# A change to a kernel

A Trainium2 kernel in raw Bass. Each change is traced through the code before it is run; then its result is given, and at the end why.

## The inputs

From the reference program:

~~~python
D_MODEL = 1024
BATCH = 1
SEQ = 256
DEPTH = 2
CHUNK = 64
N_META = 16
N_PAD = CHUNK - N_META
N_MIXERS = 2
RMS_EPS = 1e-6
L2_EPS = 1e-6
GDN_QK_HEADS = 8
GDN_V_HEADS = 16
GDN_HEAD_DIM = 128
GDN_CONV = 4
GDN_KEY_DIM = GDN_QK_HEADS * GDN_HEAD_DIM
GDN_VAL_DIM = GDN_V_HEADS * GDN_HEAD_DIM
GDN_QKV_DIM = 2 * GDN_KEY_DIM + GDN_VAL_DIM
GDN_IN = GDN_QKV_DIM + GDN_VAL_DIM + 2 * GDN_V_HEADS
ML_HEADS = 4
ML_QK_DIM = 128
ML_V_DIM = 256
ML_GATE_CAP = 15.0
ML_QK_TOT = ML_HEADS * ML_QK_DIM
ML_V_TOT = ML_HEADS * ML_V_DIM
ML_IN = 2 * ML_QK_TOT + 2 * ML_V_TOT + 2 * ML_HEADS
FFN_DIM = 2816
FFN_CONV = 3
N_GDN_LAYERS = (DEPTH + 1) // 2
N_ML_LAYERS = DEPTH // 2
CONV_WIDTH = 512
CONV_K = 3
SWA_HEADS = 8
SWA_KV_HEADS = 2
SWA_HEAD_DIM = 64
WINDOW = 128
SWA_BLOCK = 128
GLA_HEADS = 4
GLA_DK = 64
GLA_DV = 128
GLA_GATE_RANK = 16
GLA_GATE_TAU = 16.0
GLA_CHUNK = 64
MLA_HEADS = 4
MLA_Q_RANK = 256
MLA_KV_RANK = 128
MLA_NOPE = 64
MLA_ROPE = 32
MLA_V = 128
MLA_BLOCK = 128
def setup_inputs(seed=0):
    out = dict(first_inputs(seed))
    for name, value in second_inputs(seed + 1).items():
        if name != "x":
            out[name + "_2"] = value
    return out
def setup_inputs(seed=0):
    import zlib
    import numpy as np
    out = dict(_drawn_inputs(seed))
    spreads = {}
    factors = {'ev_sinks_2': 8.0,
     'od_gla_w_gate_2': 3.784,
     'od_gla_b_gate_2': 8.0,
     'od_gla_norm_g_2': 8.0,
     'od_mla_q_norm_g_2': 8.0,
     'od_mla_kv_norm_g_2': 8.0}
    for name, (base, spread) in spreads.items():
        noise = np.random.default_rng([zlib.crc32(name.encode()), seed]).standard_normal(out[name].shape)
        drawn = base * np.exp(spread * noise) if base else spread * noise
        out[name] = __import__('jax').numpy.asarray(drawn.astype(out[name].dtype))
    for name, factor in factors.items():
        out[name] = (out[name] * factor).astype(out[name].dtype)
    return out
~~~

## The kernel

This version passes the check below. Parts that the changes do not touch are left out, as marked.

~~~python
from contextlib import ExitStack
import numpy as np
import concourse.bass as bass
from concourse import mybir
from concourse.alu_op_type import AluOpType as ALU
F32 = mybir.dt.float32
F32R = mybir.dt.float32r
ACT = mybir.ActivationFunctionType
AX = mybir.AxisListType.X
P = 128
D = 1024
KC = D // P
N_META, SEQ = 16, 256
T1 = N_META + SEQ
T2 = SEQ
# ... lines 16 to 18 left out
GK, GV, GD = 8, 16, 128
# ... lines 20 to 36 left out
AHEAD = 3
# ... lines 38 to 93 left out
PHASES = [("gdn_in", "tiles", 48), ("gdn_out", "wide", 16), ("up0", "tiles", 44), ("down0", "wide", 22),
          ("ml_in", "tiles", 25), ("ml_out", "wide", 8), ("up1", "tiles", 44), ("down1", "wide", 22),
          ("ev_in", "tiles", 18), ("ev_out", "wide", 8), ("up2", "tiles", 44), ("down2", "wide", 22),
          ("od_in", "tiles", 17), ("od_out", "wide", 8), ("up3", "tiles", 44), ("down3", "wide", 22)]
FIRST_BLOCK, _n = {}, 0
for _name, _kind, _count in PHASES:
    FIRST_BLOCK[_name] = _n
    _n += _count
NBLOCKS = _n
COUNT = {n: c for n, _, c in PHASES}
def constants():
# ... lines 105 to 129 left out
    ang = (np.arange(T2, dtype=np.float32)[:, None] * freq[None]).T
# ... lines 131 to 142 left out
def lay_out(a):
# ... lines 144 to 148 left out
    def ffn(gate, up, down):
        both = np.stack([gate.reshape(D, FC, P), up.reshape(D, FC, P)], 2).reshape(D, 2 * f)
# ... lines 151 to 155 left out
    both = np.stack([values.reshape(D, 4, P), inputs.reshape(D, 4, P)], 2).reshape(D, 1024)
# ... lines 157 to 160 left out
    none = np.zeros((D, 48), np.float32)
# ... lines 162 to 164 left out
    mlg = np.zeros((D, P), np.float32)
# ... lines 166 to 181 left out
    def rows(v):
        return v.reshape(-1, P).T
    put("norm_w", rows(a["norm_w"].reshape(8, D)))
# ... lines 185 to 196 left out
    for name in ("ln_mix", "ln_ffn"):
        put(name, rows(np.stack([a[name + "_g_2"], a[name + "_b_2"]], 1).reshape(4, D)))
# ... lines 199 to 214 left out
    hs = np.concatenate([a["meta_tokens"], a["x"][0]], 0).T.reshape(KC, P, T1).transpose(1, 0, 2)
# ... lines 216 to 219 left out
def build(nc, stream, params, consts, mla, hs_in, out, table):
# ... lines 221 to 238 left out
    rs, rsr = shared("rs", [P, 2, T1], "rsr", [P, 2, T1])
# ... lines 240 to 253 left out
    def cn(name, rows=P, lo=0, cols=None):
# ... lines 255 to 263 left out
    block_used = sem("block_used")
# ... lines 265 to 283 left out
                sp.dma_start(raw[:, s, :], stream[(r + 1) * SLOTS + s]).then_inc(block_loaded[s], 16)
        for n in range(rounds * SLOTS, NBLOCKS):
            sp.wait_ge(block_split, n - SLOTS + 1)
            sp.dma_start(raw[:, n % SLOTS, :], stream[n]).then_inc(block_loaded[n % SLOTS], 16)
    def split_hi(act, n, i=0):
        s = n % SLOTS
        act.wait_ge(block_loaded[s], i * (16 * 8 // SLOTS) + 16 * (n // SLOTS + 1))
        if n >= SLOTS:
            act.wait_ge(block_used, i * 8 + (n - SLOTS + 1))
        nc.scalar.activation(whi[:, s, :], raw[:, s, :], ACT.Copy).then_inc(hi_split, 1)
    def split_lo(dve, n, i=0):
        s = n % SLOTS
        dve.wait_ge(hi_split, i * 8 + (n + 1))
# ... lines 297 to 302 stand in the diff
        if n >= 16:
            with engine.Fori(0, n // 8) as i:
                for j in range(8):
                    split(engine, b0 + j, i)
        for j in range(n // 8 * 8 if n >= 16 else 0, n):
            split(engine, b0 + j)
    def three(out_, slot, c, hi, lo, start, stop):
        w = slice(c * P, (c + 1) * P)
        nc.tensor.matmul(out_, whi[:, slot, w], hi, start=start, stop=False)
        nc.tensor.matmul(out_, whi[:, slot, w], lo, start=False, stop=False)
        return nc.tensor.matmul(out_, wlo[:, slot, w], hi, start=False, stop=stop)
    def pe_tiles(pe, phase, g0, name, count=None, meanwhile=lambda k: None):
        b0, n = FIRST_BLOCK[phase], count or COUNT[phase]
        T = width(phase)
        mm = nc.tensor.matmul
        for k in range(KC + 1):
            if k < KC:
                w = slice(k * P, (k + 1) * P)
                pe.wait_ge(*S("norm", "act").at(f"{name}_hi{k}"))
                for j in range(AHEAD):
# ... lines 323 to 326 left out
                    mm(o, whi[:, s, w], xs[:, k, 0:T], start=(k == 0), stop=False)
                    mm(o, wlo[:, s, w], xs[:, k, 0:T], start=False, stop=False)
            if k:
                meanwhile(k - 1)
                w = slice((k - 1) * P, k * P)
                pe.wait_ge(*S("norm", "dve").at(f"{name}_lo{k - 1}"))
                for j in range(AHEAD):
                    last = mm(rhs_out(g0 + j, phase), whi[:, (b0 + j) % SLOTS, w], xs[:, KC + k - 1, 0:T], start=False, stop=(k == KC))
                    if k == KC:
                        last.then_inc(block_used, 1)
        def tile(j, i=0):
# ... lines 338 to 340 left out
            for k in range(KC):
                last = three(rhs_out(g, phase), (b0 + j) % SLOTS, k, xs[:, k, 0:T], xs[:, KC + k, 0:T], k == 0, k == KC - 1)
            last.then_inc(block_used, 1)
        turns = (n - AHEAD) // 8
        if turns:
            with pe.Fori(0, turns) as i:
                for j in range(AHEAD, AHEAD + 8):
                    tile(j, i)
        for j in range(AHEAD + turns * 8, n):
            tile(j)
    def width(phase):
        if FIRST_BLOCK[phase] < FIRST_BLOCK["ev_in"]:
            return T1
        return TB if phase in ("up2", "od_in", "up3") else T2
    def rhs_out(g, phase):
        return bank[g % 8][:, 0:width(phase)]
    def wide_done(engine, phase, m):
        if m < 7:
            engine.wait_ge(*S("wide", "pe").at(f"{phase}_m{m}"))
        else:
            engine.wait_ge(block_used, used_after(phase))
    ML_HALF = 24
    def pe_wide(pe, phase, g0, ready, bank_ready=lambda pe, b: None):
# ... lines 364 to 388 stand in the diff
                rows(k)
    def pe_sum(pe, name, g, src, T):
        pe.wait_ge(bank_free, g + 1)
        for m in range(KC):
# ... lines 393 to 401 stand in the diff
        pe_sum(pe, name, g, lambda m: sq[:, m, :], T1)
    def pre_act(act, name, g, ready, meanwhile=lambda: None):
        for m in range(KC):
            ready(act, m)
            nc.scalar.activation(sq[:, m, :], hs[:, m, :], ACT.Square).then_inc(*S("norm", "act").mark(f"{name}_{m}"))
        meanwhile()
        act_scale(act, name, g, rs[:, 0, :], T1, D, eps_1)
        pre_act_hi(act, name)
    def pre_dve(dve, name, row):
        dve.wait_ge(*S("norm", "act").at(f"{name}_scale"))
        for m in range(KC):
            nc.vector.scalar_tensor_tensor(y[:, m, :], hs[:, m, :], pv("norm_w", row * KC + m), rs[:, 0, :],
                                           ALU.mult, ALU.mult).then_inc(*S("norm", "dve").mark(f"{name}_x{m}"))
# ... lines 415 to 426 left out
    def mix_dve(dve, name, src, n, ready):
        ready(dve)
        for k in range(n):
            T = src(k).shape[1]
            dve.wait_ge(*S("norm", "act").at(f"{name}_hi{k}"))
            nc.vector.tensor_tensor(hf[:, n + k, 0:T], src(k), hf[:, k, 0:T].bitcast(F32), ALU.subtract
# ... lines 433 to 438 left out
    def sums_pe(pe, name, src, g, parts, T):
        for m, first, last_one in parts:
# ... lines 441 to 444 left out
            last = nc.tensor.matmul(bank[g % 8][:, 0:T], ones, ap, start=first, stop=last_one)
# ... lines 446 to 455 left out
    def post_act(act, name, g, phase):
# ... lines 457 to 459 left out
        split_hi(act, used_after(phase) + AHEAD - 1)
        act.wait_ge(*S("norm", "pe").at(name))
        nc.scalar.activation(rs[:, 1, :], bank[g % 8][:, 0:T1], ACT.Ln, bias=eps_1, scale=1.0 / D).then_inc(*S("norm", "act").mark(f"{name}_ln"))
        act.wait_ge(*S("norm", "act").at(f"{name}_ln"))
        nc.scalar.activation(rs[:, 1, :], rs[:, 1, :], ACT.Exp, scale=-0.5).then_inc(*S("norm", "act").mark(f"{name}_scale"))
    def post_dve(dve, name, g, row, split):
# ... lines 466 to 475 left out
        for m in range(1, AHEAD + 2):
            scaled(m)
        split()
        for m in range(AHEAD + 2, KC):
# ... lines 480 to 483 left out
    def add_y(dve, name, m):
        v = S("norm", "dve")
        nc.vector.tensor_tensor(y[:, m, :], y[:, m, :], rs[:, 1, :], ALU.mult).then_inc(*v.mark(f"{name}_y{m}"))
        dve.wait_ge(*v.at(f"{name}_y{m}"))
        nc.vector.tensor_tensor(hs[:, m, :], hs[:, m, :], y[:, m, :], ALU.add).then_inc(*v.mark(f"{name}_h{m}"))
    def pair_sum(dve, name, m, T):
        v = S("norm", "dve")
        dve.wait_ge(*S("norm", "act").at(f"{name}_{m}"))
        nc.vector.tensor_tensor(sq[:, m, 0:T], sq[:, m - 1, 0:T], sq[:, m, 0:T], ALU.add).then_inc(*v.mark(f"{name}_pair{m}"))
    def pairs_in_wave(pe, name, g, T):
        def src(m):
            return "dve", f"{name}_pair{m}", sq[:, m, 0:T]
        def meanwhile(k):
            if k % 2 == 0 and k:
                sums_pe(pe, name, src, g, ((k - 1, k == 2, False),), T)
            if k == KC - 1:
                sums_pe(pe, name, src, g, ((KC - 1, False, True),), T)
        return meanwhile
    def next_dve(dve, post, name, row, phase):
        def lo(m):
            dve.wait_ge(*S("norm", "act").at(f"{name}_hi{m}"))
            nc.vector.scalar_tensor_tensor(xs[:, KC + m, :], hs[:, m, :], pv("norm_w", row * KC + m), xs[:, m, :].bitcast(F32),
                                           ALU.mult, ALU.subtract).then_inc(*S("norm", "dve").mark(f"{name}_lo{m}"))
        for m in range(KC):
            add_y(dve, post, m)
            if m:
                lo(m - 1)
            if m % 2 == 0 and m:
                pair_sum(dve, name, m - 1, T1)
# ... lines 513 to 518 stand in the diff
            nc.scalar.activation(xs[:, m, :], hs[:, m, :], ACT.Copy, scale=pv("norm_w", row * KC + m)).then_inc(*S("norm", "act").mark(f"{name}_hi{m}"))
# ... lines 520 to 526 stand in the diff
            nc.vector.tensor_tensor(xs[:, KC + m, 0:T2], X(m), xs[:, m, 0:T2].bitcast(F32), ALU.subtract
                                    ).then_inc(*S("norm", "dve").mark(f"{name}_lo{m}"))
        for m in range(KC):
            add_y(dve, post, m)
            if m:
                lo(m - 1)
        lo(KC - 1)
        split_lo(dve, fourth("ev_in"))
    def last_act(act, post, name):
        for m in range(KC):
            act.wait_ge(*S("norm", "dve").at(f"{post}_h{m}"))
            nc.scalar.activation(xs[:, m, 0:T2], X(m), ACT.Copy).then_inc(*S("norm", "act").mark(f"{name}_hi{m}"))
            if m == 4:
                split_hi(act, fourth("ev_in"))
# ... lines 541 to 563 left out
            i = loop.enter_context(engine.Fori(0, 5))
            if steps_:
                loop.enter_context(steps_.repeat(5))
            for j in range(4):
                pair(j, i, 0)
        for j in range(2):
            pair(j, None, 40)
    def ffn_tiles(f, g0, j, i, base):
        t = 2 * j + base
        if f < 2:
            lo = AT[f"ffn{f}"][0]
            W = par[:, lo:lo + 176].rearrange("p (t k) -> p t k", k=4)
            w = [W[:, i * 8 + (t + a) if i is not None else t + a, :] for a in range(2)]
# ... lines 577 to 596 stand in the diff
            else:
                for a in range(2):
                    wb = w_bias[:, 2 * j + a:2 * j + a + 1]
                    act.wait_ge(*v.at(f"u{f}_{base}_{j}{a}", i))
                    nc.scalar.activation(wb, tiles[a][0][:, T2:T2 + 1], ACT.Copy).then_inc(*st.mark(f"wb{f}_{base}_{j}{a}"))
# ... lines 602 to 608 stand in the diff
        T = T1 if f < 2 else T2
        dve.wait_ge(*S("norm", "act").at(f"pre{2 * f + 1}_scale" if f < 2 else f"ln{2 * f - 4}v_scale"))
        def pair(j, i, base):
            t, ii = base + 2 * j, 0 if i is None else i
            tiles = ffn_tiles(f, g0, j, i, base)
            def scaled(a):
                dve.wait_ge(block_used, ii * 8 + (b0 + t + a + 1))
# ... lines 616 to 628 stand in the diff
        pairs(dve, pair, st)
    def ffn_pool(pool, f, g0):
        st, T = S("ffn", "pool"), T1 if f < 2 else T2
        def pair(j, i, base):
            ii = 0 if i is None else i
            k = base // 2 + j
            h = cv[:, 2 * j + 1, 0:T]
            hi = hf[:, k if i is None else i * 4 + k, 0:T]
            lo = hf[:, FC + k if i is None else i * 4 + (FC + k), 0:T]
            if f < 2:
                pool.wait_ge(*S("ffn", "act").at(f"silu{f}_{base}_{j}", i))
                nc.gpsimd.tensor_tensor(h, cv[:, 2 * j, 0:T], h, ALU.mult).then_inc(*st.mark(f"h{f}_{base}_{j}"))
                pool.wait_ge(*st.at(f"h{f}_{base}_{j}", i))
            else:
                pool.wait_ge(bank_free, ii * 8 + (8 + g0 + base + 2 * j + 2))
            nc.gpsimd.tensor_copy(hi, h).then_inc(*st.mark(f"hi{f}_{base}_{j}"))
# ... lines 645 to 653 left out
    for name, n in (("pre0", 1), ("gdn_g", 1), ("gdn_in", 32), ("gdn_out", 8), ("post0", 1), ("pre1", 1), ("up0", 44), ("down0", 8),
                    ("post1", 1), ("pre2", 1), ("ml_in", 13), ("ml_out", 8), ("post2", 1), ("pre3", 1), ("up1", 44),
                    ("down1", 8), ("post3", 1),
                    ("ev_in", 6), ("ev_out", 8), ("lm0", 1), ("lv0", 1), ("up2", 44), ("down2", 8), ("lm1", 1), ("lv1", 1),
                    ("od_in", 17), ("od_out", 8), ("lm2", 1), ("lv2", 1), ("up3", 44), ("down3", 8), ("lm3", 1), ("lv3", 1)):
        G[name] = _g
        _g += n
    def used_after(phase):
        return FIRST_BLOCK[phase] + COUNT[phase]
# ... lines 663 to 711 left out
    def gates_pe(pe, name, g, cols, base, width, T, rhs, ready):
        w = pv(base, 0, KC * width).rearrange("p (k n) -> p k n", k=KC)
        for n, (lo, m) in enumerate(cols):
            pe.wait_ge(bank_free, g + n + 1)
            for k in range(KC):
                if n == 0:
                    pe.wait_ge(*ready(k))
                last = nc.tensor.matmul(bank[(g + n) % 8][0:m, 0:T], w[:, k, lo:lo + m], rhs(k), start=(k == 0), stop=(k == KC - 1))
# ... lines 720 to 723 left out
        rows = lambda name: pv(name, rows=GROWS)
# ... lines 725 to 742 left out
    def gdn_squares_pool(pool):
        pl, c0 = S("gdn", "pool"), CONV0["gdn_in"]
        pool.wait_ge(*S("gates", "pe").at("gdn0"))
        for t in range(2 * GK):
            pool.wait_ge(conv_taken, 8 + c0 + t + 1)
            dst = (y, sq)[t // GK][:, t % GK, :]
            nc.gpsimd.tensor_tensor(dst, big[:, t, :], big[:, t, :], ALU.mult).then_inc(*pl.mark(f"sq{t}"))
# ... lines 750 to 753 left out
    def gdn_in_dve(dve):
        st_, g0, b0 = S("gin", "dve"), G["gdn_in"], FIRST_BLOCK["gdn_in"]
        dve.wait_ge(bank_free, 8 + g0)
        with dve.Fori(0, 4) as i, st_.repeat(4):
            for j in range(4):
                split_lo(dve, b0 + 2 * j + AHEAD, i)
                conv_rest(dve, st_, S("gin", "act"), f"c{j}", gdn_in_tiles(j, i), i, 4)
                split_lo(dve, b0 + 2 * j + AHEAD + 1, i)
    def gdn_in_act(act):
        st_, g0, b0, c0 = S("gin", "act"), G["gdn_in"], FIRST_BLOCK["gdn_in"], CONV0["gdn_in"]
        with act.Fori(0, 4) as i, st_.repeat(4):
            for j in range(4):
                split_hi(act, b0 + 2 * j + AHEAD, i)
                act.wait_ge(block_used, i * 8 + (b0 + 2 * j + 2))
# ... lines 768 to 770 left out
                split_hi(act, b0 + 2 * j + AHEAD + 1, i)
# ... lines 772 to 774 left out
    Z0 = FIRST_BLOCK["gdn_in"] + 2 * GK + GV
    def z_pe(pe, j):
# ... lines 777 to 784 left out
        last.then_inc(block_used, 1)
    def z_out_act(act, j):
        act.wait_ge(block_used, Z0 + j + 1)
        nc.scalar.activation(big[:, 32 + j, :], bank[3 + j % 2][:, 0:T1], ACT.Copy).then_inc(*S("gdn", "act").mark(f"z{j}"))
    def gdn_pe(pe):
# ... lines 790 to 849 left out
        for k in range(GK):
# ... lines 851 to 859 left out
            if k > 1:
                pe.wait_ge(*a_.at(f"D{k - 2}"))
# ... lines 862 to 1081 left out
    def gdn_act(act):
        m, v, a_, pl = S("gdn", "pe"), S("gdn", "dve"), S("gdn", "act"), S("gdn", "pool")
        A = nc.scalar.activation
        split = lambda j: split_hi(act, Z0 + j + AHEAD)
# ... lines 1086 to 1114 left out
        for k in range(GK):
# ... lines 1116 to 1121 left out
            for a in range(2):
                for c in (1, 2):
                    w = slice(256 * a + (c - 1) * P, 256 * a + c * P)
                    A(decay[k % 2][:, w], bank[EB[k % 2]][:, w], ACT.Exp, bias=col(bias, c, 2 * k + a)
                      ).then_inc(*a_.mark(f"D{k}" if (a, c) == (1, 2) else f"D{k}_{a}{c}"))
# ... lines 1127 to 1257 left out
    def gdn_dve(dve):
        m, v, a_, pl = S("gdn", "pe"), S("gdn", "dve"), S("gdn", "act"), S("gdn", "pool")
        tt, ts, stt = nc.vector.tensor_tensor, nc.vector.tensor_scalar, nc.vector.scalar_tensor_tensor
        split = lambda j: split_lo(dve, Z0 + j + AHEAD)
# ... lines 1262 to 1292 left out
        for k in range(GK):
            dve.wait_ge(*a_.at(f"D{k}"))
# ... lines 1295 to 1351 left out
        for q in range(4):
            w = slice(32 * q, 32 * q + 32)
            if q < 3:
                t_col = slice(32 * (q % 2), 32 * (q % 2) + 32)
                nc.vector.transpose(TD[w, :, t_col].rearrange("p n j -> p j n"), u_lane[w, :, :]).then_inc(*v.mark(f"T{q}"))
# ... lines 1357 to 1428 left out
    def gdn_pool(pool):
# ... lines 1430 to 1442 left out
        for k in range(GK):
            pool.wait_ge(*a_.at(f"D{k}"))
# ... lines 1445 to 1478 left out
    vt = work[:, 3640:4408].rearrange("p (b d) -> p b d", b=3)
    n_sq = [work[:, 5176 + s * T1:5176 + (s + 1) * T1] for s in range(2)]
    d_sq = work[:, 6424:6424 + T1]
    ML_FIRST = 13
    _b = lambda n: bank[(G["ml_in"] + n) % 8]
    ML_A, ML_B, ML_C, ML_D, ML_E, ML_F = (_b(n) for n in (5, 6, 7, 10, 11, 12))
    ml_bank = lambda t: _b(t) if t < ML_FIRST else _b(8 + (t - ML_FIRST) % 2)
    VB = [(ML_D, ML_E)] + [(ML_A, ML_B)] * (MH - 1)
    def ml_gates_act(act, split):
        g, s, v = G["ml_in"], S("ml", "act"), S("ml", "dve")
        A = nc.scalar.activation
        nc.scalar.preload_act_table_set(SIGMOID)
# ... lines 1491 to 1497 stand in the diff
        A(i_row, i_row, ACT.Identity, bias=pv("ml_ib", rows=MH)).then_inc(*s.mark("ib"))
        act.wait_ge(*s.at("fb"))
        A(f_row, f_row, ACT.Tanh, scale=1.0 / GATE_CAP).then_inc(*s.mark("tf"))
        act.wait_ge(*s.at("ib"))
        A(i_row, i_row, ACT.Tanh, scale=1.0 / GATE_CAP).then_inc(*s.mark("i"))
        nc.scalar.preload_act_table_set(LN_EXP)
        act.wait_ge(*s.at("tf"))
        A(s_row, f_row, ACT.Abs).then_inc(*s.mark("af"))
        act.wait_ge(*s.at("af"))
        A(s_row, s_row, ACT.Exp, scale=-GATE_CAP).then_inc(*s.mark("ef"))
        act.wait_ge(*s.at("ef"))
        A(s_row, s_row, ACT.Ln, bias=1.0).then_inc(*s.mark("lf"))
        split(2)
    def scan(dve, s, tag, src, other, op, T, meanwhile=lambda n: None):
        step, n = 1, 0
        while step < T:
            if n:
                dve.wait_ge(*s.at(f"{tag}{n - 1}"))
            nc.vector.tensor_tensor(other[..., step:T], src[..., step:T], src[..., 0:T - step], op).then_inc(*s.mark(f"{tag}{n}a"))
            nc.vector.tensor_copy(other[..., 0:step], src[..., 0:step]).then_inc(*s.mark(f"{tag}{n}"))
            src, other = other, src
            meanwhile(n)
            step, n = step * 2, n + 1
        dve.wait_ge(*s.at(f"{tag}{n - 1}"))
        return src
    def ml_product(dve, t):
        s = S("ml", "dve")
        dve.wait_ge(block_used, FIRST_BLOCK["ml_in"] + t + 1)
# ... lines 1526 to 1533 stand in the diff
        ts, stt, tt = nc.vector.tensor_scalar, nc.vector.scalar_tensor_tensor, nc.vector.tensor_tensor
        dve.wait_ge(*S("norm", "act").at("pre2_scale"))
# ... lines 1536 to 1542 stand in the diff
        dve.wait_ge(*s.at("minf"))
        tt(f_row, f_row, s_row, ALU.subtract).then_inc(*s.mark("logf"))
        ml_tile_dve(dve, 3)
        dve.wait_ge(*s.at("logf"))
        between = {2: 4, 6: 5}
        b = scan(dve, s, "b", f_row, t4_row, ALU.add, T1, lambda n: ml_tile_dve(dve, between[n]) if n in between else None)
        ml_tile_dve(dve, 6)
        stt(c_row, i_row, GATE_CAP, b, ALU.mult, ALU.subtract).then_inc(*s.mark("c"))
        nc.vector.tensor_copy(bsum_row, b).then_inc(*s.mark("bsum"))
        dve.wait_ge(*s.at("bsum"))
        nc.vector.tensor_copy(f_row, c_row).then_inc(*s.mark("c2"))
        dve.wait_ge(*s.at("c2"))
        between = {2: 7, 6: 8}
# ... lines 1556 to 1565 left out
    def ml_in_act(act):
        b0 = FIRST_BLOCK["ml_in"]
        ml_gates_act(act, lambda t: split_hi(act, b0 + t + TAIL))
        for t in range(3, 6):
            split_hi(act, b0 + t + TAIL)
# ... lines 1571 to 1574 left out
        for t in range(6, 13):
            split_hi(act, b0 + t + TAIL)
    def ml_tile_pe(pe, t):
        n = FIRST_BLOCK["ml_in"] + t
# ... lines 1579 to 1585 left out
        last.then_inc(block_used, 1)
# ... lines 1587 to 1663 left out
    def ml_act(act):
        m, v, a_ = S("ml", "pe"), S("ml", "dve"), S("ml", "act")
        A = nc.scalar.activation
        step = lambda t: split_hi(act, FIRST_BLOCK["ml_in"] + t + TAIL)
# ... lines 1668 to 1691 left out
        def scale(h):
# ... lines 1693 to 1695 left out
            A(rden, rden, ACT.Exp, scale=-0.5).then_inc(*a_.mark(f"rs{h}"))
# ... lines 1697 to 1723 left out
    def ml_dve(dve):
# ... lines 1725 to 1750 left out
        def scaled(h):
            dve.wait_ge(*a_.at(f"rs{h}"))
# ... lines 1753 to 1806 left out
    def ln_src(name):
        def src(m):
            return ("dve", f"{name}_ysum{YSUM - 1}", rs[:, 1, 0:T2]) if m == 0 else ("dve", f"{name}_y{m}", yt(m))
# ... lines 1810 to 1813 left out
                                                  (6, False, False), (7, False, True)), T2)
        keep_clock(pe, g + 1, 8)
    def ln_act(act, n, which, layer, phase):
        name, g, a_ = f"ln{n}", G[f"lm{n}"], S("norm", "act")
        gain, beta = (pv(which, (2 * layer + s) * KC, KC) for s in range(2))
        if phase:
            act.wait_ge(block_used, used_after(PHASE_BEFORE[phase]) - 1)
            nc.scalar.activation(xs[:, 0:KC, T2:TB], alone(beta, 2), ACT.Copy).then_inc(*a_.mark(f"{name}_bhi"))
        for m in range(KC):
            act.wait_ge(*S("norm", "dve").at(f"{name}_c{m}"))
            if phase:
                nc.scalar.activation(xs[:, m, 0:T2], yt(m), ACT.Copy, scale=gain[:, m:m + 1]).then_inc(*a_.mark(f"{name}_hi{m}"))
            nc.scalar.activation(sqt(m), yt(m), ACT.Square).then_inc(*a_.mark(f"{name}v_{m}"))
# ... lines 1827 to 1833 stand in the diff
        stt = nc.vector.scalar_tensor_tensor
        gain, beta = (pv(which, (2 * layer + s) * KC, KC) for s in range(2))
        total = rs[:, 1, 0:T2]
        for m in range(KC):
            wide_done(dve, wide, m)
            stt(yt(m), X(m), ALPHA, bank[(g - 8 + m) % 8][:, 0:T2], ALU.mult, ALU.add).then_inc(*st.mark(f"{name}_y{m}"))
            if 1 <= m < YSUM:
                dve.wait_ge(*st.at(f"{name}_y{m}"))
                if m > 1:
                    dve.wait_ge(*st.at(f"{name}_ysum{m - 1}"))
                nc.vector.tensor_tensor(total, yt(0) if m == 1 else total, yt(m), ALU.add).then_inc(*st.mark(f"{name}_ysum{m}"))
            if m == 1:
                nc.vector.memset(w_bias[:, 0:1], 0.0).then_inc(bank_free, 1)
# ... lines 1847 to 1856 left out
                ).then_inc(*st.mark(f"{name}_lo{m}"))
        dve.wait_ge(*S("norm", "pe").at(name + "m"))
        for m in range(KC):
            stt(yt(m), bank[g % 8][:, 0:T2], -1.0 / D, yt(m), ALU.mult, ALU.add).then_inc(*st.mark(f"{name}_c{m}"))
            if m == KC - 1:
                dve.wait_ge(*st.at(f"{name}_c{m}"))
                nc.vector.memset(w_bias[:, 0:1], 0.0).then_inc(bank_free, 1)
            if phase and m:
                lo(m - 1)
            if m % 2 == 0 and m:
                pair_sum(dve, name + "v", m - 1, T2)
        if phase:
            lo(KC - 1)
# ... lines 1870 to 1875 stand in the diff
        for m in range(KC):
            nc.vector.scalar_tensor_tensor(yt(m), yt(m), pv(which, 2 * layer * KC + m), rs[:, 0, 0:T2], ALU.mult, ALU.mult
                                           ).then_inc(*st.mark(f"ln{n}_g{m}"))
    def residual_act(act, n, which, layer):
        for m in range(KC):
            act.wait_ge(*S("norm", "dve").at(f"ln{n}_g{m}"))
            nc.scalar.activation(X(m), yt(m), ACT.Identity, bias=pv(which, (2 * layer + 1) * KC + m)).then_inc(*S("norm", "act").mark(f"ln{n}_x{m}"))
    PHASE_BEFORE = {"up2": "ev_out", "od_in": "down2", "up3": "od_out"}
    EV_FIRST = 6
    def ev_in_act(act):
        g0, b0 = G["ev_in"], FIRST_BLOCK["ev_in"]
        for t in range(EV_FIRST):
            split_hi(act, b0 + t + TAIL)
            act.wait_ge(block_used, b0 + t + 1)
            nc.scalar.activation(big[:, 12 + t, 0:T2], bank[(g0 + t) % 8][:, 0:T2], ACT.Copy).then_inc(bank_free, 1)
    OD_KINDS = [(ACT.Identity, 0.125)] * 2 + [(ACT.Identity, 1.0)] * 6 + [(ACT.Silu, 1.0)] * 4 + [(ACT.Identity, 1.0)] * 5
    def od_in_act(act):
# ... lines 1893 to 1899 stand in the diff
            nc.scalar.activation(big[:, t, 0:T2], bk[:, 0:T2], fn, scale=scale, bias=wb).then_inc(bank_free, 1)
    def od_in_dve(dve):
        g0, b0, v = G["od_in"], FIRST_BLOCK["od_in"], S("od", "dve")
        dve.wait_ge(*S("norm", "act").at("ln1v_scale"))
        for t in range(COUNT["od_in"]):
# ... lines 1905 to 1911 stand in the diff
    probs = work[:, 0:2048]
    ptr = work[:, 2048:4096]
    st8 = lambda k: work[:, 4096 + 8 * k:4104 + 8 * k]
    qrot = [work[0:96, 4160 + h * T2:4160 + (h + 1) * T2] for h in range(4)]
    krot = [work[0:96, 5184 + h * T2:5184 + (h + 1) * T2] for h in range(4)]
    spare = big[:, 18:24, :].rearrange("p a b -> p (a b)")
    vmla = spare[:, 0:1024].rearrange("p (b d) -> p b d", b=2)
    vswa = spare[:, 1024:1280].rearrange("p (b d) -> p b d", b=2)
    krr, tmp96 = work[0:96, 6208:6464], work[0:96, 6464:6720]
    def halves(U):
        return range(U // 2), range(U // 2, U)
    def attn_pe(pe, ph, units, vtok, meanwhile=lambda n: None):
        m, v, a_ = S(ph, "pe"), S(ph, "dve"), S(ph, "act")
        mm = nc.tensor.matmul
        U = len(units)
        for n in range(QB):
# ... lines 1928 to 1935 left out
            meanwhile(2 * n)
# ... lines 1937 to 1945 left out
            meanwhile(2 * n + 1)
# ... lines 1947 to 1954 left out
    def attn_act(act, ph, U, sink, slot, meanwhile=lambda n: None):
        m, v, a_ = S(ph, "pe"), S(ph, "dve"), S(ph, "act")
        A = nc.scalar.activation
        for n in range(QB):
# ... lines 1959 to 1967 left out
            meanwhile(2 * n)
# ... lines 1969 to 1972 left out
            meanwhile(2 * n + 1)
# ... lines 1974 to 1976 left out
    def attn_dve(dve, ph, U, scale, mask, sink, meanwhile=lambda n: None):
        m, v, a_ = S(ph, "pe"), S(ph, "dve"), S(ph, "act")
        ts, stt, tt = nc.vector.tensor_scalar, nc.vector.scalar_tensor_tensor, nc.vector.tensor_tensor
        for n in range(QB):
# ... lines 1981 to 1989 left out
            for us in halves(U):
# ... lines 1991 to 1994 left out
                if sink:
                    tt(mx, mx, pv("sinks", 0, 8)[:, w], ALU.max).then_inc(*v.mark(f"ms{n}_{us[0]}"))
                    dve.wait_ge(*v.at(f"ms{n}_{us[0]}"))
                    tt(es, pv("sinks", 0, 8)[:, w], mx, ALU.subtract).then_inc(*v.mark(f"es{n}_{us[0]}"))
                ts(ng, mx, -1.0, None, ALU.mult).then_inc(*v.mark(f"e{n}_{us[0]}"))
            meanwhile(2 * n)
# ... lines 2001 to 2012 left out
            meanwhile(2 * n + 1)
# ... lines 2014 to 2054 left out
    def ev_tile_pe(pe, j):
        n = FIRST_BLOCK["ev_in"] + j
# ... lines 2057 to 2063 left out
        last.then_inc(block_used, 1)
# ... lines 2065 to 2091 left out
    def even_act(act):
        v, m, a_ = S("swa", "dve"), S("swa", "pe"), S("swa", "act")
        A = nc.scalar.activation
        b0 = FIRST_BLOCK["ev_in"]
        def tile(j):
            split_hi(act, b0 + j + TAIL)
            if j < 14 and j % 2 == 0:
                act.wait_ge(block_used, b0 + j + 1)
# ... lines 2100 to 2145 left out
    def even_dve(dve):
        v, m, a_, e = S("swa", "dve"), S("swa", "pe"), S("swa", "act"), S("ev", "dve")
        ts, stt, tt = nc.vector.tensor_scalar, nc.vector.scalar_tensor_tensor, nc.vector.tensor_tensor
        b0 = FIRST_BLOCK["ev_in"]
        mask, sinks = cn("swa_mask"), pv("sinks", 0, 8)
        def tile(j):
            split_lo(dve, b0 + j + TAIL)
            if j < 14 and j % 2:
                z = cv[:, (j - 7) // 2, 0:T2]
                dve.wait_ge(block_used, b0 + j + 1)
                dve.wait_ge(*S("ev", "act").at(f"tile{j - 1}"))
                tt(z, z, bank[5][:, 0:T2], ALU.mult).then_inc(*e.mark(f"tile{j}"))
            if j >= 14:
                dve.wait_ge(block_used, b0 + j + 1)
# ... lines 2160 to 2169 left out
        def masked(j):
# ... lines 2171 to 2184 left out
            tt(mx, mx, sk, ALU.max).then_inc(*v.mark(f"ms{j}"))
            dve.wait_ge(*v.at(f"ms{j}"))
# ... lines 2187 to 2243 left out
    def gla_scores_pe(pe, parts):
        mm = nc.tensor.matmul
        for part in parts:
# ... lines 2247 to 2249 left out
            for h in range(4):
# ... lines 2251 to 2258 left out
                elif part == PH:
# ... lines 2260 to 2277 left out
    def gla_keys_dve(dve, parts):
        v, tt = S("gla", "dve"), nc.vector.tensor_tensor
        b = LB_SUM
        for part in parts:
# ... lines 2282 to 2288 left out
            else:
                n = part - PH
                size = 64 << n
                for t in range(2):
                    halves = b[:, t, :].rearrange("p (n two k) -> p n two k", two=2, k=size)
                    r = halves[:, :, 0, size - 1].unsqueeze(2).to_broadcast([P, T2 // (2 * size), size])
                    for dst, half in ((KP[n], 0), (QP[n], 1)):
                        tt(dst[:, t, :].rearrange("p (n k) -> p n k", k=size), halves[:, :, half, :], r, ALU.subtract
# ... lines 2297 to 2310 left out
        last = mm(bank[4][:, 0:T2], ones, csq[2], start=True, stop=True)
# ... lines 2312 to 2327 left out
    def odd_act(act):
# ... lines 2329 to 2351 left out
        for h in range(4):
            act.wait_ge(*m.at(f"ss{h}"))
            A(gs[h], bank[3 + h][:, 0:T2], ACT.Ln, scale=1.0 / 128, bias=eps_1).then_inc(*a_.mark(f"l{h}"))
# ... lines 2355 to 2389 left out
    def odd_pool(pool):
# ... lines 2391 to 2396 left out
        for part in range(PH + 2):
# ... lines 2398 to 2402 left out
            for t in range(2):
                for dst, src, half in ((KP[part - PH], 2, 0), (QP[part - PH], 0, 1)):
                    d = dst[:, t, :].rearrange("p (n k) -> p n k", k=size)
# ... lines 2406 to 2410 left out
    crs = [cv[:, 7, 0:T2], rs[:, 1, 0:T2]]
# ... lines 2412 to 2438 left out
    def mla_norm_act(act):
# ... lines 2440 to 2442 left out
        for n, name in enumerate(("q", "kv")):
            A(crs[n], bank[3 + n][:, 0:T2], ACT.Ln, scale=1.0 / (256, 128)[n], bias=eps_1).then_inc(*a_.mark(f"l{name}"))
# ... lines 2445 to 2490 left out
    eps_1 = con_eps[:, 0:1]
    eps_o = con_eps[:, 1:2]
    eps_ln = con_eps[:, 2:3]
# ... lines 2494 to 2507 left out
    def _(pool):
        nc.gpsimd.memset(con_eps[:, 2:3], LN_EPS).then_inc(*S("init", "pool").mark("epsln"))
        nc.gpsimd.memset(con_eps[:, 0:1], RMS_EPS).then_inc(*S("init", "pool").mark("eps"))
# ... lines 2511 to 2520 left out
    def _(act):
        act.wait_ge(hs_loaded, 16)
        act.wait_ge(*S("init", "pool").at("epsq"))
        nc.scalar.preload_act_table_set(LN_EXP)
        pre_act(act, "pre0", G["pre0"], lambda act, m: None, lambda: [split_hi(act, n) for n in range(AHEAD)])
        act.wait_ge(loaded, 32)
        gdn_gates_act(act)
        nc.scalar.preload_act_table_set(SILU)
        gdn_in_act(act)
        nc.scalar.preload_act_table_set(LN_EXP)
        gdn_act(act)
        gdn_mix_act(act)
        split_all(act, split_hi, "gdn_out", 0, COUNT["gdn_out"] - 1)
        nc.scalar.preload_act_table_set(LN_EXP)
        post_act(act, "post0", G["post0"], "gdn_out")
# ... lines 2536 to 2542 stand in the diff
        ml_in_act(act)
        ml_act(act)
        split_all(act, split_hi, "ml_out", 1, COUNT["ml_out"] - 2)
        nc.scalar.preload_act_table_set(LN_EXP)
        post_act(act, "post2", G["post2"], "ml_out")
# ... lines 2548 to 2554 stand in the diff
        ev_in_act(act)
        nc.scalar.preload_act_table_set(LN_EXP)
        even_act(act)
        split_all(act, split_hi, "ev_out", 1)
        nc.scalar.preload_act_table_set(LN_EXP)
        ln_act(act, 0, "ln_mix", 0, 'up2')
# ... lines 2561 to 2567 stand in the diff
        act.dma_start(MLAW, mla).then_inc(mla_loaded, 16)
        nc.scalar.preload_act_table_set(SILU)
        od_in_act(act)
        residual_act(act, 1, "ln_ffn", 0)
        nc.scalar.preload_act_table_set(LN_EXP)
        odd_act(act)
        mix_act(act, "od", mix2, 8, odd_done)
        split_all(act, split_hi, "od_out", 1)
        nc.scalar.preload_act_table_set(LN_EXP)
        ln_act(act, 2, "ln_mix", 1, 'up3')
# ... lines 2578 to 2584 stand in the diff
    @block.vector
    def _(dve):
        nc.vector.memset(rs[:, 0, 0:1], 0.0).then_inc(bank_free, 8)
        nc.vector.memset(rs[:, 1, 0:1], 0.0).then_inc(conv_taken, 8)
        dve.wait_ge(loaded, 32)
        for n in range(AHEAD):
            split_lo(dve, n)
        pre_dve(dve, "pre0", 0)
        gdn_gates_dve(dve)
        gdn_in_dve(dve)
        gdn_dve(dve)
        gdn_mix_dve(dve)
        split_all(dve, split_lo, "gdn_out", 0, COUNT["gdn_out"] - 1)
# ... lines 2598 to 2604 stand in the diff
        ml_dve(dve)
        split_all(dve, split_lo, "ml_out", 1, COUNT["ml_out"] - 2)
# ... lines 2607 to 2613 stand in the diff
        even_dve(dve)
        split_all(dve, split_lo, "ev_out", 1, COUNT["ev_out"] - 2)
# ... lines 2616 to 2622 stand in the diff
        mix_dve(dve, "od", mix2, 8, odd_done)
        split_all(dve, split_lo, "od_out", 1, COUNT["od_out"] - 2)
# ... lines 2625 to 2631 stand in the diff
    def _(pe):
        pe.wait_ge(loaded, 32)
        pre_pe(pe, "pre0", G["pre0"])
        gates_pe(pe, "gdn", G["gdn_g"], ((0, GROWS),), "gdn_gates", GROWS, T1, xk, lambda k: S("norm", "dve").at(f"pre0_x{k}"))
        pe_tiles(pe, "gdn_in", G["gdn_in"], "pre0", 32)
        gdn_pe(pe)
        in_wave = lambda name: pairs_in_wave(pe, name, G[name], T1)
        ln_wave = lambda n: pairs_in_wave(pe, f"ln{n}v", G[f"lv{n}"], T2)
        pe_wide(pe, "gdn_out", G["gdn_out"], mix_ready("gdn"), gdn_banks_read)
        post_pe(pe, "post0", G["post0"])
        pe_tiles(pe, "up0", G["up0"], "pre1", None, in_wave("pre1"))
        pe_wide(pe, "down0", G["down0"], ffn_ready(0))
# ... lines 2644 to 2646 left out
        pe_wide(pe, "ml_out", G["ml_out"], mix_ready("ml"), ml_banks_read)
        post_pe(pe, "post2", G["post2"])
        pe_tiles(pe, "up1", G["up1"], "pre3", None, in_wave("pre3"))
        pe_wide(pe, "down1", G["down1"], ffn_ready(1))
# ... lines 2651 to 2656 left out
        pe_wide(pe, "down2", G["down2"], ffn_ready(2))
# ... lines 2658 to 2663 left out
        pe_wide(pe, "down3", G["down3"], ffn_ready(3))
# ... lines 2665 to 2669 left out
def kernel(**inputs):
# ... lines 2671 to 2681 left out
    return np.ascontiguousarray(result.reshape(P, KC, T2).transpose(2, 1, 0).reshape(1, T2, D))
~~~

## The check

Each version is built for the chip and then run in the instruction-level simulator with its race detector on. The run must end, and the outputs must be finite and agree with the reference within bounds. A version can fail by a data race, a semaphore race, a deadlock, NaN or inf, wrong values, a read of memory that it has not written, or a refusal by the build. The simulator fills memory that was never written with NaN and refuses most reads of bytes that still belong to an earlier tile.

## Change 1, to the kernel above

~~~diff
--- before.py
+++ after.py
@@ -297,6 +297,8 @@
         nc.vector.tensor_tensor(wlo[:, s, :], raw[:, s, :], whi[:, s, :].bitcast(F32), ALU.subtract).then_inc(block_split, 1)
     def fourth(phase):
         return FIRST_BLOCK[phase] + AHEAD
+    def fifth(phase):
+        return FIRST_BLOCK[phase] + AHEAD + 1
     def split_all(engine, split, phase, lo=0, count=None):
         b0 = FIRST_BLOCK[phase] + AHEAD + lo
         n = min(count or COUNT[phase] - lo, NBLOCKS - b0)
@@ -364,25 +366,32 @@
         b0, n = FIRST_BLOCK[phase], COUNT[phase]
         T = T1 if b0 < FIRST_BLOCK["ev_in"] else T2
         up = ML_HALF if phase == "ml_out" else 0
-        def rows(k, i=None):
+        def rows(k, i=None, ms=range(8)):
             at = k if i is None else i * 8 + k
             lo = n + k if i is None else i * 8 + (n + k)
             pe.wait_ge(block_split, (0 if i is None else i * 8) + (b0 + k + 1))
             ready(pe, k, i)
-            for m in range(8):
+            for m in ms:
                 if k == 0 and i is None:
                     pe.wait_ge(bank_free, g0 + m + 1)
                     bank_ready(pe, (g0 + m) % 8)
                 last = three(rhs_out(g0 + m, phase), (b0 + k) % SLOTS, m, hf[:, up + at, 0:T], hf[:, up + lo, 0:T], k == 0, k == n - 1)
                 if i is None and k == n - 1 and m < 7:
                     last.then_inc(*S("wide", "pe").mark(f"{phase}_m{m}"))
-            last.then_inc(block_used, 1)
+            if ms[-1] == 7:
+                last.then_inc(block_used, 1)
         if n == 22:
             rows(0)
             with pe.Fori(0, 2) as i:
                 for k in range(1, 9):
                     rows(k, i)
             for k in range(17, 22):
+                rows(k)
+        elif phase == "ml_out":
+            for ms in (range(5), range(5, 8)):
+                for k in range(2):
+                    rows(k, None, ms)
+            for k in range(2, n):
                 rows(k)
         else:
             for k in range(n):
@@ -393,9 +402,10 @@
             pe.wait_ge(*S("norm", "act").at(f"{name}_{m}"))
             last = nc.tensor.matmul(bank[g % 8][:, 0:T], ones, src(m), start=(m == 0), stop=(m == KC - 1))
         last.then_inc(*S("norm", "pe").mark(name))
-    def act_scale(act, name, g, dst, T, count, eps):
+    def act_scale(act, name, g, dst, T, count, eps, meanwhile=lambda: None):
         act.wait_ge(*S("norm", "pe").at(name))
         nc.scalar.activation(dst, bank[g % 8][:, 0:T], ACT.Ln, bias=eps, scale=1.0 / count).then_inc(bank_free, 1)
+        meanwhile()
         act.wait_ge(bank_free, 8 + g + 1)
         nc.scalar.activation(dst, dst, ACT.Exp, scale=-0.5).then_inc(*S("norm", "act").mark(f"{name}_scale"))
     def pre_pe(pe, name, g):
@@ -513,6 +523,7 @@
         lo(KC - 1)
         pair_sum(dve, name, KC - 1, T1)
         split_lo(dve, fourth(phase))
+        split_lo(dve, fifth(phase))
     def next_act(act, post, name, row, g, phase):
         for m in range(KC):
             act.wait_ge(*S("norm", "dve").at(f"{post}_h{m}"))
@@ -520,7 +531,7 @@
             nc.scalar.activation(sq[:, m, :], hs[:, m, :], ACT.Square).then_inc(*S("norm", "act").mark(f"{name}_{m}"))
             if m == 4:
                 split_hi(act, fourth(phase))
-        act_scale(act, name, g, rs[:, 0, :], T1, D, eps_1)
+        act_scale(act, name, g, rs[:, 0, :], T1, D, eps_1, meanwhile=lambda: split_hi(act, fifth(phase)))
     def last_dve(dve, post, name):
         def lo(m):
             dve.wait_ge(*S("norm", "act").at(f"{name}_hi{m}"))
@@ -577,20 +588,20 @@
         else:
             w = [None] * 2
         return [(bank[(g0 + t + a) % 8], 2 * j + a, w[a]) for a in range(2)]
-    TAIL = 4
+    TAIL, FFN_TAIL = 4, 5
     w_bias = head_v[:, 0:8]
     def ffn_act(act, f, g0):
         st, v, b0, c0 = S("ffn", "act"), S("ffn", "dve"), FIRST_BLOCK[f"up{f}"], CONV0[f"up{f}"]
         def pair(j, i, base):
             t, ii = base + 2 * j, 0 if i is None else i
             tiles = ffn_tiles(f, g0, j, i, base)
-            split_hi(act, b0 + t + TAIL, ii)
+            split_hi(act, b0 + t + FFN_TAIL, ii)
             act.wait_ge(conv_taken, ii * 8 + (c0 + t + 2))
             if f < 2:
                 for a in range(2):
                     act.wait_ge(*v.at(f"u{f}_{base}_{j}{a}", i))
                     conv_first(st, f"f{f}_{base}_{j}", tiles, 3, a)
-                split_hi(act, b0 + t + 1 + TAIL, ii)
+                split_hi(act, b0 + t + 1 + FFN_TAIL, ii)
                 act.wait_ge(bank_free, ii * 8 + (8 + g0 + t + 2))
                 o = cv[:, 2 * j, :]
                 nc.scalar.activation(o, o, ACT.Silu).then_inc(*st.mark(f"silu{f}_{base}_{j}"))
@@ -602,7 +613,7 @@
                     if a == 0:
                         act.wait_ge(*st.at(f"wb{f}_{base}_{j}0", i))
                         nc.scalar.activation(cv[:, 2 * j, 0:T2], tiles[0][0][:, 0:T2], ACT.Silu, bias=wb).then_inc(*st.mark(f"silu{f}_{base}_{j}"))
-                        split_hi(act, b0 + t + 1 + TAIL, ii)
+                        split_hi(act, b0 + t + 1 + FFN_TAIL, ii)
         pairs(act, pair, st)
     def ffn_dve(dve, f, g0):
         st, a_, b0 = S("ffn", "dve"), S("ffn", "act"), FIRST_BLOCK[f"up{f}"]
@@ -616,13 +627,13 @@
                 u = tiles[a][0][:, 0:T]
                 nc.vector.tensor_tensor(u, u, rs[:, 0, 0:T], ALU.mult).then_inc(*st.mark(f"u{f}_{base}_{j}{a}"))
             scaled(0)
-            split_lo(dve, b0 + t + TAIL, ii)
+            split_lo(dve, b0 + t + FFN_TAIL, ii)
             scaled(1)
             if f < 2:
                 conv_rest(dve, st, a_, f"f{f}_{base}_{j}", tiles, i, 3)
-                split_lo(dve, b0 + t + 1 + TAIL, ii)
+                split_lo(dve, b0 + t + 1 + FFN_TAIL, ii)
             else:
-                split_lo(dve, b0 + t + 1 + TAIL, ii)
+                split_lo(dve, b0 + t + 1 + FFN_TAIL, ii)
                 dve.wait_ge(*a_.at(f"wb{f}_{base}_{j}1", i))
                 nc.vector.scalar_tensor_tensor(cv[:, 2 * j + 1, 0:T2], tiles[1][0][:, 0:T2], w_bias[:, 2 * j + 1:2 * j + 2], cv[:, 2 * j, 0:T2],
                                                ALU.add, ALU.mult).then_inc(bank_free, 2)
@@ -1491,7 +1502,6 @@
         act.wait_ge(block_used, FIRST_BLOCK["ml_in"] + 1)
         A(i_row, bank[g % 8][0:MH, 0:T1], ACT.Copy).then_inc(*s.mark("row_i"))
         A(f_row, bank[g % 8][32:32 + MH, 0:T1], ACT.Copy).then_inc(bank_free, 1)
-        split(0)
         split(1)
         act.wait_ge(*v.at("row_f"))
         A(f_row, f_row, ACT.Identity, bias=pv("ml_fb", rows=MH)).then_inc(*s.mark("fb"))
@@ -1526,8 +1536,7 @@
         nc.vector.tensor_tensor(big[:, ML_TILES[t - 1], :], ml_bank(t)[:, 0:T1], rs[:, 0, :], ALU.mult
                                 ).then_inc(*((bank_free, 1) if t < ML_FIRST else s.mark(f"tile{t}")))
     def ml_tile_dve(dve, t):
-        if t:
-            ml_product(dve, t)
+        ml_product(dve, t)
         split_lo(dve, FIRST_BLOCK["ml_in"] + t + TAIL)
     def ml_gates_dve(dve):
         s, a_ = S("ml", "dve"), S("ml", "act")
@@ -1536,7 +1545,7 @@
         dve.wait_ge(bank_free, 8 + G["ml_in"] + 1)
         tt(i_row, i_row, rs[0:MH, 0, :], ALU.mult).then_inc(*s.mark("row_i"))
         tt(f_row, f_row, rs[0:MH, 0, :], ALU.mult).then_inc(*s.mark("row_f"))
-        for t in range(3):
+        for t in range(1, 3):
             ml_tile_dve(dve, t)
         dve.wait_ge(*a_.at("lf"))
         ts(f_row, f_row, GATE_CAP, 0.0, ALU.mult, ALU.min).then_inc(*s.mark("minf"))
@@ -1827,7 +1836,7 @@
             if phase and m == 4:
                 split_hi(act, fourth(phase))
         act.wait_ge(bank_free, 8 + g + 1)
-        act_scale(act, name + "v", g + 1, rs[:, 0, 0:T2], T2, D, eps_ln)
+        act_scale(act, name + "v", g + 1, rs[:, 0, 0:T2], T2, D, eps_ln, meanwhile=lambda: split_hi(act, fifth(phase)) if phase else None)
     def ln_dve(dve, n, which, layer, phase, wide, split):
         name, g = f"ln{n}", G[f"lm{n}"]
         st, a_ = S("norm", "dve"), S("norm", "act")
@@ -1870,6 +1879,7 @@
         pair_sum(dve, name + "v", KC - 1, T2)
         if phase:
             split_lo(dve, fourth(phase))
+            split_lo(dve, fifth(phase))
     def residual_dve(dve, n, which, layer):
         st = S("norm", "dve")
         dve.wait_ge(*S("norm", "act").at(f"ln{n}v_scale"))
@@ -1893,7 +1903,8 @@
         g0, b0, a_, v = G["od_in"], FIRST_BLOCK["od_in"], S("od", "act"), S("od", "dve")
         for t, (fn, scale) in enumerate(OD_KINDS):
             bk, wb = bank[(g0 + t) % 8], w_bias[:, t % 8:t % 8 + 1]
-            split_hi(act, b0 + t + TAIL)
+            if t:
+                split_hi(act, b0 + t + TAIL)
             act.wait_ge(*v.at(f"u{t}"))
             nc.scalar.activation(wb, bk[:, T2:T2 + 1], ACT.Copy, scale=scale).then_inc(*a_.mark(f"wb{t}"))
             act.wait_ge(*a_.at(f"wb{t}"))
@@ -1905,7 +1916,8 @@
             u = bank[(g0 + t) % 8][:, 0:T2]
             dve.wait_ge(block_used, b0 + t + 1)
             nc.vector.tensor_tensor(u, u, rs[:, 0, 0:T2], ALU.mult).then_inc(*v.mark(f"u{t}"))
-            split_lo(dve, b0 + t + TAIL)
+            if t:
+                split_lo(dve, b0 + t + TAIL)
             if t == 8:
                 residual_dve(dve, 1, "ln_ffn", 0)
     QB = 2
@@ -2536,7 +2548,7 @@
         next_act(act, "post0", "pre1", 2, G["pre1"], "up0")
         nc.scalar.preload_act_table_set(SILU)
         ffn_act(act, 0, G["up0"])
-        split_all(act, split_hi, "down0", 1, COUNT["down0"] - 2)
+        split_all(act, split_hi, "down0", 2, COUNT["down0"] - 3)
         nc.scalar.preload_act_table_set(LN_EXP)
         post_act(act, "post1", G["post1"], "down0")
         next_act(act, "post1", "pre2", 4, G["pre2"], "ml_in")
@@ -2548,7 +2560,7 @@
         next_act(act, "post2", "pre3", 6, G["pre3"], "up1")
         nc.scalar.preload_act_table_set(SILU)
         ffn_act(act, 1, G["up1"])
-        split_all(act, split_hi, "down1", 1, COUNT["down1"] - 2)
+        split_all(act, split_hi, "down1", 2, COUNT["down1"] - 3)
         nc.scalar.preload_act_table_set(LN_EXP)
         post_act(act, "post3", G["post3"], "down1")
         last_act(act, "post3", "b2")
@@ -2561,7 +2573,7 @@
         nc.scalar.preload_act_table_set(SILU)
         ffn_act(act, 2, G["up2"])
         residual_act(act, 0, "ln_mix", 0)
-        split_all(act, split_hi, "down2", 1)
+        split_all(act, split_hi, "down2", 2)
         nc.scalar.preload_act_table_set(LN_EXP)
         ln_act(act, 1, "ln_ffn", 0, 'od_in')
         act.wait_ge(block_used, used_after("down2"))
@@ -2578,7 +2590,7 @@
         nc.scalar.preload_act_table_set(SILU)
         ffn_act(act, 3, G["up3"])
         residual_act(act, 2, "ln_mix", 1)
-        split_all(act, split_hi, "down3", 1)
+        split_all(act, split_hi, "down3", 2)
         nc.scalar.preload_act_table_set(LN_EXP)
         ln_act(act, 3, "ln_ffn", 1, None)
         residual_act(act, 3, "ln_ffn", 1)
@@ -2598,7 +2610,7 @@
         post_dve(dve, "post0", G["post0"], 1, lambda: split_lo(dve, used_after("gdn_out") + AHEAD - 1))
         next_dve(dve, "post0", "pre1", 2, "up0")
         ffn_dve(dve, 0, G["up0"])
-        split_all(dve, split_lo, "down0", 1, COUNT["down0"] - 2)
+        split_all(dve, split_lo, "down0", 2, COUNT["down0"] - 3)
         post_dve(dve, "post1", G["post1"], 3, lambda: split_lo(dve, used_after("down0") + AHEAD - 1))
         next_dve(dve, "post1", "pre2", 4, "ml_in")
         ml_gates_dve(dve)
@@ -2607,7 +2619,7 @@
         post_dve(dve, "post2", G["post2"], 5, lambda: split_lo(dve, used_after("ml_out") + AHEAD - 1))
         next_dve(dve, "post2", "pre3", 6, "up1")
         ffn_dve(dve, 1, G["up1"])
-        split_all(dve, split_lo, "down1", 1, COUNT["down1"] - 2)
+        split_all(dve, split_lo, "down1", 2, COUNT["down1"] - 3)
         post_dve(dve, "post3", G["post3"], 7, lambda: split_lo(dve, used_after("down1") + AHEAD - 1))
         last_dve(dve, "post3", "b2")
         split_all(dve, split_lo, "ev_in", 1, EV_FIRST)
@@ -2616,7 +2628,7 @@
         ln_dve(dve, 0, "ln_mix", 0, 'up2', "ev_out", lambda: split_lo(dve, used_after("ev_out") + AHEAD - 1))
         ffn_dve(dve, 2, G["up2"])
         residual_dve(dve, 0, "ln_mix", 0)
-        split_all(dve, split_lo, "down2", 1, COUNT["down2"] - 2)
+        split_all(dve, split_lo, "down2", 2, COUNT["down2"] - 3)
         ln_dve(dve, 1, "ln_ffn", 0, 'od_in', "down2", lambda: split_lo(dve, used_after("down2") + AHEAD - 1))
         od_in_dve(dve)
         odd_dve(dve)
@@ -2625,7 +2637,7 @@
         ln_dve(dve, 2, "ln_mix", 1, 'up3', "od_out", lambda: split_lo(dve, used_after("od_out") + AHEAD - 1))
         ffn_dve(dve, 3, G["up3"])
         residual_dve(dve, 2, "ln_mix", 1)
-        split_all(dve, split_lo, "down3", 1)
+        split_all(dve, split_lo, "down3", 2)
         ln_dve(dve, 3, "ln_ffn", 1, None, "down3", lambda: split_lo(dve, used_after("down3") + AHEAD - 1))
         residual_dve(dve, 3, "ln_ffn", 1)
     @block.tensor
~~~

### Trace

1. Hunks in order, without judgement.
 - `fifth(phase)` names block first+4.
 - `pe_wide` gives `rows` an `ms` argument; `ml_out` runs m 0..4 for k=0,1, then m 5..7, then k≥2. `block_used` rises only when `ms[-1] == 7`.
 - `act_scale` gains `meanwhile` between Ln and Exp.
 - `next_dve`, `next_act`, `ln_act` and `ln_dve` split the fifth block (`whi`, `wlo`, `hi_split`, `block_split`).
 - `ffn_act` and `ffn_dve` move from TAIL 4 to FFN_TAIL 5.
 - `ml_in` and `od_in` drop their t=0 split.
 - `split_all` for down0..down3 starts at lo=2, with counts cut by one where given.

2. Is every block split exactly once and in order? For up0, `gdn_out` with lo 0 and count 15 covers gdn_out+3..+17, which is up0+1. `post` adds up0+2, `fourth` +3, `fifth` +4. The FFN covers t=0..42: up0+5 to up0+48. With 44 blocks in up0, +48 is down0+4. `split_all(..., "down0", 2, 19)` begins at down0+3+2 = +5 and ends at +23 = ml_in+1. Then come +2 (`post`), +3, +4, and `split(1)` gives ml_in+5. Both engines agree, so the counts close.

3. The same for down2: ACT starts at down2+5 with 20 blocks and ends at od_in+2; DVE has 19, ending at +1, and the `ln_dve` split supplies +2. Then fourth and fifth are od_in+3 and +4, and `if t:` resumes at +5. For down3 `min(..., NBLOCKS - b0)` clips to 22-5 = 17 blocks on both engines. These close too.

4. `ml_out`: do the split rows spoil accumulation? Each bank m sees k=0, then k=1, then 2..7; `start=(k == 0)` comes first in each bank. The k=0 bank waits stand inside the m loop, so banks 5..7 are still waited for before use. Block 0 increments in the second `ms` pass before block 1 does, so `block_used` order holds. The `_m{m}` marks are made at k=7 in order of m. No fault appears here.

5. Slot reuse. `split_hi` of block n executes `act.wait_ge(block_used, i * 8 + (n - SLOTS + 1))`. The definition of SLOTS is among the lines left out. The loops of eight blocks use a fixed `n % SLOTS`, so SLOTS divides 8; AHEAD is 3 and a fourth block is split while the three of the wave are still unused, so SLOTS is 4 or 8. A slot is `[P, 1024]` fp32, 4 KiB, in each of raw, `whi` and `wlo`: 12 KiB. Eight slots take 96 KiB per partition; `big` with 48 rows of 272 floats takes 51 KiB, the 44 rows of `hf` that the FFN uses about 47 KiB, `xs` 17, hs, y and sq 25.5. That is already about 236 KiB, against the 224 KiB that the Trainium skill's SBUF page gives, unless some of these alias. With four slots the same buffers make about 188 KiB. The printed lines point to 4; `TAIL = 4` and `AHEAD = 3` fit it. Aliasing in unseen lines leaves this short of proof.

6. Does the fifth split hang with SLOTS 4? `split_hi(b0+4)` needs `block_used` b0+1. PE raises that at k=8 of the wave after `lo7`. DVE issues `lo(KC - 1)` and `pair_sum` before its own split of the fifth, and ACT reaches the split only after the norm sum. PE needs nothing from the Exp for the wave. It closes.

7. FFN pairs, f<2, SLOTS 4. At t=0 the splits b0+5 and b0+6 need blocks 1 and 2 used, which the wave does. At a middle t=16, split t+6 needs block t+2 = 18 used; its bank was freed with tile 10, in an earlier pair. At t=42 the second split is down0+4, needing down0's block 0 used. PE's `rows(0)` waits `bank_free, g0 + m + 1` for all eight m, that is tiles 36..43 freed. For f<2, ACT has issued both `conv_first` before this split, and DVE runs `conv_rest` before its `split_lo`; the following wait `bank_free, 8+g0+t+2` agrees that this pair's banks are released there. The lines of `conv_rest` are left out. This path appears free.

8. FFN, f≥2, last pair t=42: which ACT instructions come first? The loop is `for a in range(2)`: for a=0 it waits for u, writes `wb..0`, and inside `if a == 0:` runs Silu and then `split_hi(act, b0 + t + 1 + FFN_TAIL, ii)`. Only afterwards does a=1 write `wb..1`. The block is b0+48 = down2+4. With SLOTS 4 the wait is `block_used >= down2+1`: the first block of down2 must be finished.

9. What does PE need to finish it? `rows(0)` uses the default `ms`, so the increment follows m=7. With g0(down2) = G[up2]+44, m=7 waits `bank_free >= G[up2]+52`, which is the initial 8 plus every release through up2's tile 43. m=6 needs tile 42. Those two come from DVE's last-pair `scalar_tensor_tensor(...).then_inc(bank_free, 2)`, placed after `dve.wait_ge(*a_.at(f"wb{f}_{base}_{j}1", i))`, and before that stands `split_lo(dve, b0 + t + 1 + FFN_TAIL, ii)`, which itself waits `hi_split` for down2+4.

10. Can anything break the ring? ACT waits for PE's down2 block 0; PE waits for banks of tiles 42 and 43; DVE, which frees them, waits for ACT's `hi_split` and `wb1`. ACT's queue is in order, so `wb1` cannot pass the waiting split. Pool only waits on `bank_free` here. With the old TAIL the second split was down2+3, whose wait is `block_used >= down2`, met by up2's own tile 43; the ring did not exist. Under SLOTS 8 the new wait would be down2-3 and would pass.

11. Earlier f≥2 pairs: t=40 gives down2+2, needing up2 tile 42 used, whose bank was released with tile 34. So only the final pair closes the ring, and up3 with down3 would repeat it.

12. Weighing: block order, `ml_out` accumulation and the fifth splits hold. The expected failure is a certain stall at the end of up2, on every schedule, provided SLOTS is 4, which the space sum and the surrounding constants favour. No race or wrong value is met earlier. The forecast is a deadlock; the remaining doubt is the unseen SLOTS line.

Verdict before the run: it deadlocks (chance of passing: 22 in 100).

### Result

The version deadlocked.

~~~text
DeadlockException: Deadlock detected!
simulate(): machine quiescent with 29 timeline(s) still parked — deadlock:
  core 0 I-13208: parked on SemWait { wait: SyncWait { sync_type: semaphore, id: 110, ant_name: Some("bank_free"), wait_mode: sem_ge_imm, wait_value: Some(241), wait_reg: None }, receive_overhead_ns: 29 }
  core 0 I-15618: parked on SemWait { wait: SyncWait { sync_type: semaphore, id: 108, ant_name: Some("block_split"), wait_mode: sem_ge_reg, wait_value: None, wait_reg: Some("SP_tmp_98") }, receive_overhead_ns: 0 }
  core 0 I-2984: parked on SemWait { wait: SyncWait { sync_type: semaphore, id: 109, ant_name: Some("block_used"), wait_mode: sem_ge_imm, wait_value: Some(300), wait_reg: None }, receive_overhead_ns: 8 }
[cut]
~~~

## Trying a fix

Steps 8 to 10 found it. `block_used` 300 is `down2`+1, wanted before `split_hi` of block 303; `bank_free` 241 is `rows(0)` at m=6, awaiting tile 42. The cut list hides the rest. Both engines must split after the release, for `up3` too.

~~~diff
--- before.py
+++ after.py
@@ -614,5 +614,5 @@
                         act.wait_ge(*st.at(f"wb{f}_{base}_{j}0", i))
                         nc.scalar.activation(cv[:, 2 * j, 0:T2], tiles[0][0][:, 0:T2], ACT.Silu, bias=wb).then_inc(*st.mark(f"silu{f}_{base}_{j}"))
-                        split_hi(act, b0 + t + 1 + FFN_TAIL, ii)
+                split_hi(act, b0 + t + 1 + FFN_TAIL, ii)
         pairs(act, pair, st)
     def ffn_dve(dve, f, g0):
@@ -634,8 +634,8 @@
                 split_lo(dve, b0 + t + 1 + FFN_TAIL, ii)
             else:
-                split_lo(dve, b0 + t + 1 + FFN_TAIL, ii)
                 dve.wait_ge(*a_.at(f"wb{f}_{base}_{j}1", i))
                 nc.vector.scalar_tensor_tensor(cv[:, 2 * j + 1, 0:T2], tiles[1][0][:, 0:T2], w_bias[:, 2 * j + 1:2 * j + 2], cv[:, 2 * j, 0:T2],
                                                ALU.add, ALU.mult).then_inc(bank_free, 2)
+                split_lo(dve, b0 + t + 1 + FFN_TAIL, ii)
         pairs(dve, pair, st)
     def ffn_pool(pool, f, g0):
~~~

ACT now writes `wb1` before it waits for block 300, and DVE releases tiles 42 and 43 before it waits for `hi_split`. PE can then finish `rows(0)` of `down2`, which admits both splits. Block order and counts are unchanged, and the product still waits for `wb1`, which follows the Silu. The remaining risk is a second fault in `od_in` or `down3`, which the first run never reached, or an unseen ordering that rested on the old position. Chance of passing: 88 in 100.

The patched version passed the check.

The run confirms that both `down2` and `down3` get past their first block; the patched version was not run on a chip. The patch cures the fault and keeps the fifth block ahead. It gives up the earlier place of the second split in every pair with f≥2, where the last pair alone needed the move. "Both engines must split after the release" is too strong for ACT: its split has only to follow `wb1`. "Block 300" in the forecast is a use count, reached with block 299.

## Why change 1 failed

The rule is that an in-order queue must not wait for something which needs a release standing later in that queue, or a release that waits for a later instruction of it. It comes from the code's waits and from the Trainium skill's PSUM page, which makes the ScalarE and VectorE queues strict FIFO. Before the change TAIL 4 protected these lines: the last split waited only for uses inside `up2`. A chip would hang too (not run).

The trace in hindsight. The forecast was right, and steps 8 to 10 decided it. Step 5 inferred the slot count from partial evidence, since the SLOTS line is left out; the parked wait, 303-300+1, fixes it at 4, so the doubt in step 12 is settled. Step 7 leaned on the unprinted lines of `conv_rest`; the patched version keeps that f<2 order and ran through. Step 11's repeat at `up3` and `down3` was not seen to hang, as the first run stopped at `down2`; the patched version reorders both and passed.

To carry over. When a prefetch is moved one block further ahead in a slot ring, recompute its wait at the last trip, where it crosses into the next phase, and check that the same in-order queue does not still hold the bank release which that next phase needs, or an instruction which that release waits for.
